# Hybrid layer: pooling, gated recurrence and convolution branches, then an MLP

A Trainium2 kernel in Tile, and a series of changes to it. Each change is traced through the code, then its result is given.

The kernel runs one layer over 256 prompt tokens and 8 sample tokens, with channels on the 128 partitions and tokens along the free dimension. Weights stream in, most of them in chunks through `raw`, and are split into `whi` and `wlo`, each with four slots, so that a product is the sum of three matmuls in `mm3`, gathered in one of eight PSUM banks of tag `acc`. The scalar engine makes most casts and the activations, the vector engine the residues and most sums and PSUM evacuations, and `gpsimd` some side work. Much of this is queued by `stage` or `later` between the matmul groups; the tracked tile dependencies order the engines. `last_group` and `end` finish the last four channel tiles: `early_mm` completes tokens 128 to 263 first, `late_rows` adds the missing products for tokens 0 to 127 into `narrow`, and the normalised output is stored in pieces.

## The inputs

The reference program's inputs, by name, type and shape:

~~~text
x_prompt: float32 [1, 256, 2048]
x_sample: float32 [8, 1, 2048]
state_pool: float32 [1, 8, 15, 512]
state_lru_conv: float32 [1, 8, 3, 1024]
state_lru_h: float32 [1, 8, 1024]
state_conf_conv: float32 [1, 8, 30, 512]
g_mix: float32 [1, 2048]
w_in: float32 [1, 2048, 3584]
w_pool_grp: float32 [1, 4, 128, 128]
pool_scale: float32 [1, 512]
w_pool_br: float32 [1, 512, 2048]
w_lru_conv: float32 [1, 4, 1024]
b_lru_conv: float32 [1, 1024]
w_lru_a: float32 [1, 8, 128, 128]
b_lru_a: float32 [1, 1024]
w_lru_x: float32 [1, 8, 128, 128]
b_lru_x: float32 [1, 1024]
lru_lambda: float32 [1, 1024]
w_lru_br: float32 [1, 1024, 2048]
w_conf_conv: float32 [1, 31, 512]
b_conf_conv: float32 [1, 512]
g_conf: float32 [1, 512]
b_conf: float32 [1, 512]
w_conf_br: float32 [1, 512, 2048]
w_gate: float32 [1, 2048, 6144]
b_gate: float32 [1, 6144]
w_out: float32 [1, 2048, 2048]
g_mlp: float32 [1, 2048]
w_up: float32 [1, 2048, 8192]
w_down: float32 [1, 8192, 2048]
g_final: float32 [2048]
~~~

## The kernel

This version passes the check below. Parts that the changes do not touch are left out, as marked.

~~~python
from contextlib import ExitStack
import numpy as np
import concourse.bass as bass
import concourse.tile as tile
from concourse import mybir
from concourse._compat import with_exitstack
from concourse.masks import make_identity
F32 = mybir.dt.float32
F32R = mybir.dt.float32r
AF = mybir.ActivationFunctionType
ALU = mybir.AluOpType
AX = mybir.AxisListType
P = 128
D = 2048
TP = 256
TS = 8
N = TP + TS
KD = D // P
EPS = 1e-6
LN_EXP = "natural_log_exp_and_others"
ROOT = "abs_reciprocal_sqrt_and_small"
GELU_C = 1.5957691216057308
GELU_K = 0.044715
_PARAMS = [("pool_scale", 4), ("w_lru_conv", 32), ("b_lru_conv", 8), ("b_lru_a", 8),
# ... lines 25 to 30 left out
NPAR = _at
TAIL = 376
S_SMALL = 4 * TAIL
S_LC, S_H = S_SMALL, S_SMALL + 256
S_IN = 1824
O_POOL, O_LC, O_CC, O_H = 1824, 1884, 1908, 2028
S_OUT = 2036
PITCH = 640
SKEW = 56
HEAD = N + 512
FIRST = 8
CH = 1024
NRAW = 6
NHI = 4
LRU_AT = ((4, 1), (4, 3), (4, 5), (4, 6))
WARM = 17
LEAD = 4
SINGLE = 16
AHEAD = 3
def first_at(c):
    return KD + c * (2 * N + CH)
# ... lines 52 to 72 left out
def hybrid_step(ctx: ExitStack, tc: tile.TileContext, first, par_in, st_in, wall, y_out, st_out):
    nc = tc.nc
    cpool = ctx.enter_context(tc.tile_pool(name="cpool", bufs=1))
    psum = ctx.enter_context(tc.tile_pool(name="psum", bufs=8, space=bass.MemoryType.PSUM))
    ctx.enter_context(tc.manual_schedule())
    def f(ap):
        return ap.bitcast(F32)
    raw = cpool.tile([P, NRAW, CH], F32, name="raw")
    whi = cpool.tile([P, NHI, CH], F32R, name="whi")
    wlo = cpool.tile([P, NHI, CH], F32R, name="wlo")
    par = cpool.tile([P, NPAR], F32, name="par")
    rstd = cpool.tile([P, N], F32, name="rstd")
    a_all = cpool.tile([P, KD * PITCH], F32R, name="A")
    b_all = [cpool.tile([P, 4 * PITCH], F32, name=f"tmp{i}", tag=f"B{i}") for i in range(4)]
    qtmp = cpool.tile([P, 8 * PITCH], F32, name="qtmp", tag="Q")
    L = cpool.tile([P, 8 * PITCH], F32R, name="L", tag="L")
    X = cpool.tile([P, KD, N], F32, name="X")
    B = [b[:, :8 * N].rearrange("p (a n) -> p a n", a=8) for b in b_all]
    G = cpool.tile([P, 24, N], F32, name="G")
    st = cpool.tile([P, S_OUT - S_SMALL], F32, name="st")
    ones = cpool.tile([P, P], F32, name="ones")
    ones_r = cpool.tile([P, P], F32R, name="ones_r")
    eps = cpool.tile([P, 1], F32, name="eps")
    sp = cpool.tile([P, 16], F32, name="sp")
    gfin = cpool.tile([P, KD], F32, name="gfin")
    def pv(name, i=None, n=1):
        a, b = PCOL[name]
        return par[:, a:b] if i is None else par[:, a + i:a + i + n]
    def part(t, k, a, n):
        at = k * PITCH + SKEW + a
        return t[:, at:at + n]
    def low(t, k):
        return part(t, k, 0, N)
    def high(t, k):
        return part(t, k, N, N)
    def both(t, k):
        return part(t, k, 0, 2 * N)
    def two_of(t, k, a):
        return t[:, k * PITCH:(k + 2) * PITCH].rearrange("p (k c) -> p k c", k=2)[:, :, SKEW + a:SKEW + a + N]
    def lows(t, k):
        return two_of(t, k, 0)
    def highs(t, k):
        return two_of(t, k, N)
    def A(k):
        return high(a_all, k) if k < KD else low(a_all, k - KD)
    def acc():
        return psum.tile([P, 512], F32, name="acc", tag="acc")
    def tokens(ps):
        return ps[:, TS:TS + N]
    side, joined = cpool.tile([P, 4, TS], F32, name="side"), []
    def join(ps, by_act):
        t = side[:, len(joined) % 4, :]
        joined.append(t)
        if by_act:
            nc.scalar.copy(t, ps[:, :TS])
        else:
            nc.vector.tensor_copy(t, ps[:, :TS])
        nc.vector.tensor_tensor(ps[:, N:N + TS], ps[:, N:N + TS], t, op=ALU.add)
# ... lines 131 to 137 left out
    def dma_pair(p):
        s = (2 * p) % NRAW
        if p >= n_pairs:
            return
        if 2 * p >= SINGLE and chunks[2 * p][3] == chunks[2 * p + 1][3] == CH:
            nc.sync.dma_start(raw[:, s:s + 2, :], wall[p - FIRST // 2].rearrange("p (a c) -> p a c", a=2))
        else:
            for h in range(2):
                if chunks[2 * p + h][3]:
                    dma_part(2 * p + h, 0, chunks[2 * p + h][3])
    def dma_part(c, a, b):
        src = wall[c // 2 - FIRST // 2, :, c % 2 * CH:] if c >= FIRST else first[:, first_at(c) + 2 * N:]
        nc.sync.dma_start(raw[:, c % NRAW, a:b], src[:, a:b])
    head = [b_all[i] for i in (1, 2)]
    gm = head[0]
    def head_at(k):
        return (KD if k < 2 else 0) + k % 2 * HEAD
    def head_x(k):
        return head[k // 2][:, head_at(k):head_at(k) + N]
    def head_w(k):
        return head[k // 2][:, head_at(k) + N:head_at(k) + HEAD]
    def dma_head(k):
        a, b = head_at(k) * (k > 0), head_at(k) + HEAD
        at = KD * (k > 1) + k // 2 * 2 * HEAD
        nc.sync.dma_start(head[k // 2][:, a:b], first[:, at + a:at + b])
    def dma_x(c):
        at = first_at(c)
        nc.sync.dma_start(X[:, 2 * c:2 * c + 2, :], first[:, at:at + 2 * N].rearrange("p (k n) -> p k n", n=N))
    def split(j, half=None):
        if j >= len(chunks) or not chunks[j][3]:
            return
        r, h, lo = raw[:, j % NRAW, :], whi[:, j % NHI, :], wlo[:, j % NHI, :]
        s = slice(0, chunks[j][3])
        if half is not None:
            s = slice(half * 512, half * 512 + 512)
        nc.scalar.copy(h[:, s], r[:, s])
        nc.vector.tensor_tensor(lo[:, s], r[:, s], f(h[:, s]), op=ALU.subtract)
    def head_half(k, h):
        s = slice(k % 2 * 512 + h * 256, k % 2 * 512 + h * 256 + 256)
        return whi[:, k // 2, s], wlo[:, k // 2, s], head_w(k)[:, h * 256:h * 256 + 256]
    def cast_head(k, h):
        hi, _, w = head_half(k, h)
        nc.scalar.copy(hi, w)
    def rest_head(k, h):
        hi, lo, w = head_half(k, h)
        nc.vector.tensor_tensor(lo, w, f(hi), op=ALU.subtract)
    ALIKE = (False, N, 2 * N), (True, N, 2 * N), (False, 0, N)
    MIXED = (False, TP, 2 * N), (True, N, 2 * N), (False, 0, TP)
    TURNED = MIXED[1], MIXED[0], MIXED[2]
    def turned(gi, c, kt, m):
        return gi >= 31 and groups[gi][2] == 16 and groups[gi][0] != groups[gi - 1][0] and 8 * c + 4 * kt + m in (0, 13)
    def mm(ps, hi, lo, x, what, start, stop=False):
        low_w, a, b = what
        o = TS + N - (b - a) if b > N else TS
        nc.tensor.matmul(ps[:, o:o + b - a], lo if low_w else hi, x[:, a:b], start=start, stop=stop,
                         skip_group_check=True)
    def mm3(ps, hi, lo, x, first, last, form):
        for k in range(3):
            mm(ps, hi, lo, x, form[k], first and k == 0, last and k == 2)
# ... lines 197 to 201 left out
    delayed = []
    def stage(q, eng, cost, fns, gap=1):
        queues[q].append([eng, cost, list(fns), gap])
    def need(q, flag):
        queues[q].append(flag)
    def mark(q, flag):
        stage(q, "none", 0.0, [lambda: done.add(flag)], 0)
    def later(n, fn):
        delayed.append((now[0] + n, fn))
# ... lines 211 to 234 left out
    def spend(**kw):
        for e, c in kw.items():
            credit[e] -= c
    def inverse_root(dst, ps, scale, t):
        nc.scalar.preload_act_table_set(LN_EXP)
        nc.scalar.activation(dst, ps, AF.Ln, bias=eps, scale=scale)
        nc.scalar.activation(dst, dst, AF.Exp, scale=-0.5)
        nc.vector.tensor_tensor(t, dst, dst, op=ALU.mult)
        nc.vector.scalar_tensor_tensor(t, ps, EPS / scale, t, op0=ALU.add, op1=ALU.mult)
        nc.vector.tensor_scalar(t, t, -0.5 * scale, 1.5, op0=ALU.mult, op1=ALU.add)
        nc.vector.tensor_tensor(dst, dst, t, op=ALU.mult)
    def total_fold(pk, tmp, total):
        up, low = slice(0, 64), slice(64, P)
        nc.scalar.copy(tmp[up], total[low])
        nc.vector.tensor_tensor(total[up], total[up], tmp[up], op=ALU.add)
        nc.scalar.copy(pk[up], total[up])
        nc.vector.tensor_tensor(pk[low], total[up], f(pk)[up], op=ALU.subtract)
        spend(act=0.8, dve=0.86)
    def ones_mm(pk):
        ps = acc()
        nc.tensor.matmul(ps[:, :N], ones_r, pk, start=True, stop=True)
        return ps
    def rms_close(pk):
        ps = ones_mm(pk)
        inverse_root(rstd, ps[:, :N], 1.0, G[:, 9, :])
        spend(dve=1.4, act=0.8)
# ... lines 261 to 277 left out
    def x_of(k):
        return head_x(k) if k < 4 else X[:, k, :]
    def x_high(k):
        if k < 2:
            nc.vector.tensor_scalar(A(k), x_of(k), gm[:, k:k + 1], None, op0=ALU.mult)
        else:
            nc.scalar.activation(A(k), x_of(k), AF.Copy, scale=gm[:, k:k + 1])
    def x_low(k):
        nc.vector.scalar_tensor_tensor(A(16 + k), x_of(k), gm[:, k:k + 1], f(A(k)),
                                       op0=ALU.mult, op1=ALU.subtract)
    def x_tile(k):
        x_high(k)
        x_low(k)
# ... lines 291 to 300 left out
        def add():
            nc.vector.tensor_tensor(sq4, sq4, t, op=ALU.add)
            spend(dve=1.25)
        if j:
            later(1, add)
    def x_sum():
        nc.vector.tensor_tensor(sq4[:, 0:2, :], sq4[:, 0:2, :], sq4[:, 2:4, :], op=ALU.add)
        nc.vector.tensor_tensor(sq4[:, 0, :], sq4[:, 0, :], sq4[:, 1, :], op=ALU.add)
        spend(dve=1.2)
        later(1, lambda: total_fold(high(L, 0), G[:, 10, :], sq4[:, 0, :]))
    def x_rms():
        rms_close(high(L, 0))
        later(1, lru_x_scale)
    def softplus():
# ... lines 315 to 333 left out
        eng.tensor_scalar(sp[:, 8:16], t2, -8.0, 0.0, op0=ALU.mult, op1=ALU.add)
    def small(at, n):
        return st[:, at - S_SMALL:at - S_SMALL + n]
    tails = [b[:, 8 * N:8 * N + TAIL] for b in b_all]
    st_lc = small(S_LC, 256).rearrange("p (c b k) -> p c b k", c=8, b=8)
    st_po = [t[:, :128].rearrange("p (b k) -> p b k", b=8) for t in tails]
    st_cc = [t[:, 128:].rearrange("p (b k) -> p b k", b=8) for t in tails]
    st_h = small(S_H, 64).rearrange("p (c b) -> p c b", c=8)
    def state_move(i, move):
        move(tails[i], slice(i * TAIL, (i + 1) * TAIL))
    XC = G[:, 0:8, :]
    W = 15 + TP
    TM, GEL, RA, _ = B
    H = RA
    l_at = []
    def LH():
        if not l_at:
            l_at.append(cpool.tile([P, 8 * PITCH], F32R, name="LH", tag="L"))
        return l_at[0]
    def two(c):
        return slice(2 * c, 2 * c + 2)
    def lru_x_copy(ct, ps):
        nc.vector.tensor_copy(CT[:, ct, :], ps[:, :N])
        spend(dve=0.42)
    def lru_x_scale():
        for d, c in ((el[:, 0:4, 3:], slice(0, TP)), (st_lc[:, 0:4, :, 3], slice(TP, N))):
            nc.vector.tensor_tensor(d, CT[:, :, c], rstd[:, None, c].to_broadcast([P, 4, d.shape[2]]), op=ALU.mult)
        spend(dve=1.4)
        lru_conv(range(4))
    def lru_x_evac(ct, ps):
        nc.vector.tensor_tensor(el[:, ct, 3:], ps[:, :TP], rstd[:, :TP], op=ALU.mult)
        nc.vector.tensor_tensor(st_lc[:, ct, :, 3], ps[:, TP:N], rstd[:, TP:], op=ALU.mult)
        spend(dve=0.5)
    def lru_conv(cts):
        w0 = PCOL["w_lru_conv"][0]
        cs = slice(cts[0], cts[0] + len(cts))
        def first(ct):
            w = w0 + 4 * ct + 3
            nc.scalar.activation(XC[:, ct, :TP], el[:, ct, 3:], AF.Identity, bias=pv("b_lru_conv", ct),
                                 scale=par[:, w:w + 1])
        def product(ct, k, dst):
            w = w0 + 4 * ct + k
            nc.scalar.activation(dst[:, ct, :TP], el[:, ct, k:k + TP], AF.Copy, scale=par[:, w:w + 1])
        def gather(src):
            nc.vector.tensor_tensor(XC[:, cs, :TP], XC[:, cs, :TP], src[:, cs, :TP], op=ALU.add)
        stage("lru", "act", 0.5, [lambda ct=ct: first(ct) for ct in cts], 0)
        for k in range(3):
            dst = (RA, GEL)[k % 2]
            stage("lru", "act", 0.5, [lambda ct=ct, k=k, d=dst: product(ct, k, d) for ct in cts], 0 if k == 0 else 1)
            if k:
                stage("lru", "dve", 1.25, [lambda d=(RA, GEL)[1 - k % 2]: gather(d)], 0)
        stage("lru", "dve", 1.25, [lambda: gather(RA)])
    def lru_conv_sample():
        tmp = CT.rearrange("p c n -> p (c n)")[:, :256].rearrange("p (c b k) -> p c b k", c=8, b=8)
        xs = XC[:, :, TP:N]
        def products():
            wb = pv("w_lru_conv").rearrange("p (c k) -> p c k", c=8)[:, :, None, :].to_broadcast([P, 8, 8, 4])
            nc.gpsimd.tensor_tensor(tmp, st_lc, wb, op=ALU.mult)
            nc.gpsimd.tensor_copy(small(O_LC, 24).rearrange("p (c k) -> p c k", c=8), el[:, :, TP:TP + 3])
        def sums():
            nc.vector.tensor_reduce(xs, tmp, op=ALU.add, axis=AX.X)
            nc.vector.tensor_tensor(xs, xs, pv("b_lru_conv")[:, :, None].to_broadcast([P, 8, 8]), op=ALU.add)
        stage("lru", "pool", 1.0, [products])
        stage("lru", "dve", 0.5, [sums])
    def stage_split(q, n, hi, lo, x, gap=1):
        stage(q, "act", 0.65, [lambda i=i: nc.scalar.copy(hi(i), x(i)) for i in range(n)])
        stage(q, "dve", 0.71, [lambda i=i: nc.vector.tensor_tensor(lo(i), x(i), f(hi(i)), op=ALU.subtract)
                               for i in range(n)], gap)
    def lru_gate_mm(ct, c, j):
        assert "xc" in done
        hi, lo = whi[:, c % NHI, :], wlo[:, c % NHI, :]
        out = []
        for t in range(2):
            s = slice((2 * j + t) * P, (2 * j + t + 1) * P)
            ps = acc()
            mm3(ps, hi[:, s], lo[:, s], both(L, ct), True, True, ALIKE)
            out.append(ps)
        nc.scalar.activation(RA[:, ct, :], tokens(out[0]), AF.Sigmoid, bias=pv("b_lru_a", ct))
        nc.scalar.activation(TM[:, ct, :], tokens(out[1]), AF.Sigmoid, bias=pv("b_lru_x", ct))
        spend(act=1.0)
        if ct % 2:
            def times():
                nc.vector.tensor_tensor(XC[:, ct - 1:ct + 1, :], XC[:, ct - 1:ct + 1, :], TM[:, ct - 1:ct + 1, :],
                                        op=ALU.mult)
                spend(dve=0.71)
            later(1, times)
    def lru_tail():
        S = []
        def scratch():
            scr = cpool.tile([P, 8 * PITCH], F32, name="lscr", tag="L")
            S.append(scr[:, :8 * N].rearrange("p (a n) -> p a n", a=8))
        def tanh(ct):
            nc.scalar.activation(TM[:, ct, :], RA[:, ct, :], AF.Tanh, scale=sp[:, ct:ct + 1])
        def decay(ct):
            nc.scalar.activation(RA[:, ct, :], RA[:, ct, :], AF.Exp, scale=sp[:, 8 + ct:9 + ct])
        def reset():
            nc.gpsimd.memset(TM[:, :, 0:1], 1.0)
            nc.gpsimd.memset(RA[:, :, 0:1], 0.0)
        def root(c):
            if not S:
                scratch()
            nc.scalar.activation(S[0][:, two(c), :], TM[:, two(c), :], AF.Sqrt)
        def wide(c, dst, x):
            nc.vector.scalar_tensor_tensor(dst[:, two(c), :], RA[:, two(c), :], 1.0, x[:, two(c), :],
                                           op0=ALU.add, op1=ALU.mult)
        def a_of(c):
            nc.vector.tensor_scalar(TM[:, two(c), :], TM[:, two(c), :], -1.0, 1.0, op0=ALU.mult, op1=ALU.add)
        def times(c):
            nc.vector.tensor_tensor(RA[:, two(c), :], RA[:, two(c), :], XC[:, two(c), :], op=ALU.mult)
        def scan(ct):
            nc.vector.tensor_tensor_scan(H[:, ct, :TP], TM[:, ct, :TP], RA[:, ct, :TP], 0.0,
                                         op0=ALU.mult, op1=ALU.add)
        def sample():
            hs = H[:, :, TP:N]
            nc.gpsimd.tensor_tensor(TM[:, :, TP:N], TM[:, :, TP:N], st_h, op=ALU.mult)
            nc.gpsimd.tensor_tensor(hs, hs, TM[:, :, TP:N], op=ALU.add)
            nc.gpsimd.tensor_copy(st_h, hs)
            nc.gpsimd.tensor_copy(small(O_H, 8), H[:, :, TP - 1])
# ... lines 452 to 463 left out
    def gel_evac(ct, ps):
        assert "conv" in done
        nc.vector.tensor_tensor(GEL[:, ct, :], ps[:, :N], rstd, op=ALU.mult)
        spend(dve=0.4)
    def gelu(c0):
        cs = (c0, c0 + 1)
        def times(c, dst, t):
            nc.vector.tensor_tensor(dst[:, two(c), :], dst[:, two(c), :], t[:, two(c), :], op=ALU.mult)
        def act(c, src, func, **kw):
            nc.scalar.activation(TM[:, two(c), :], src[:, two(c), :], func, **kw)
        stage("lru", "act", 0.65, [lambda c=c: act(c, GEL, AF.Square) for c in cs], 0)
# ... lines 475 to 479 left out
    CT = G[:, 12:16, :]
    SG = G[:, 16:20, :]
    VC = G[:, 20:24, :]
    def cb_evac(ct, ps):
        nc.vector.tensor_tensor(SG[:, ct, :], ps[:, :N], rstd, op=ALU.mult)
        spend(dve=0.43)
        if ct == 3:
            later(1, lambda: nc.scalar.activation(SG, SG, AF.Sigmoid))
            later(2, scaled)
    def scaled():
        nc.vector.tensor_tensor(SG, SG, rstd[:, None, :].to_broadcast([P, 4, N]), op=ALU.mult)
        spend(dve=1.25)
    def ca_evac(ct, ps):
        nc.vector.tensor_tensor(vext[:, ct, 30:], ps[:, :TP], SG[:, ct, :TP], op=ALU.mult)
        nc.vector.tensor_tensor(st_cc[ct][:, :, 30], ps[:, TP:N], SG[:, ct, TP:], op=ALU.mult)
        spend(dve=0.5)
    def conf():
        wc = PCOL["w_conf_conv"][0]
        g4 = range(4)
        def start(ct):
            nc.scalar.activation(VC[:, ct, :TP], vext[:, ct, 30:], AF.Identity, bias=pv("b_conf_conv", ct),
                                 scale=par[:, wc + 31 * ct + 30:wc + 31 * ct + 31])
        def product(ct, k, dst):
            w = wc + 31 * ct + k
            nc.scalar.activation(dst[:, ct, :TP], vext[:, ct, k:k + TP], AF.Copy, scale=par[:, w:w + 1])
        def gather(src):
            nc.vector.tensor_tensor(VC[:, :, :TP], VC[:, :, :TP], src[:, :, :TP], op=ALU.add)
        tmp = CT.rearrange("p c n -> p (c n)")[:, :992].rearrange("p (c b k) -> p c b k", c=4, b=8)
        vs = VC[:, :, TP:N]
        def products():
            wb = pv("w_conf_conv").rearrange("p (c k) -> p c k", c=4)[:, :, None, :].to_broadcast([P, 4, 8, 31])
            for ct in g4:
                nc.gpsimd.tensor_tensor(tmp[:, ct], st_cc[ct], wb[:, ct], op=ALU.mult)
            nc.gpsimd.tensor_copy(small(O_CC, 120).rearrange("p (c k) -> p c k", c=4), vext[:, :, TP:TP + 30])
        def sums():
            nc.vector.tensor_reduce(vs, tmp, op=ALU.add, axis=AX.X)
            nc.vector.tensor_tensor(vs, vs, pv("b_conf_conv")[:, :, None].to_broadcast([P, 4, 8]), op=ALU.add)
        def total(src):
            nc.gpsimd.tensor_tensor(CT[:, 0:2, :], src[:, 0:2, :], src[:, 2:4, :], op=ALU.add)
            nc.gpsimd.tensor_tensor(CT[:, 0, :], CT[:, 0, :], CT[:, 1, :], op=ALU.add)
        kept = []
        def mean():
            kept.append(ones_mm(high(Q(), 4)))
        def halves():
            total_fold(high(Q(), 4), CT[:, 1, :], CT[:, 0, :])
        def wide(i):
            return CT[:, i, None, :].to_broadcast([P, 2, N])
        def act(ct):
            nc.scalar.activation(SG[:, ct, :], VC[:, ct, :], AF.Sigmoid, bias=pv("b_conf", ct), scale=pv("g_conf", ct))
        def affine(ct):
            nc.vector.tensor_scalar(VC[:, ct, :], VC[:, ct, :], pv("g_conf", ct), pv("b_conf", ct),
                                    op0=ALU.mult, op1=ALU.add)
        def mul(ct):
            nc.gpsimd.tensor_tensor(VC[:, ct, :], VC[:, ct, :], SG[:, ct, :], op=ALU.mult)
# ... lines 534 to 541 left out
        stage(q, "dve", 1.25, [lambda: gather(SG)])
        stage(q, "pool", 2.0, [lambda: total(VC)], 2)
        stage(q, "none", 0.0, [halves], 2)
        stage(q, "none", 0.0, [mean])
        stage(q, "act", 0.4, [lambda: nc.scalar.activation(CT[:, 2, :], kept[0][:, :N], AF.Copy, scale=4.0)])
        stage(q, "dve", 0.62, [lambda c=c: nc.vector.tensor_tensor(VC[:, two(c), :], VC[:, two(c), :], wide(2),
                                                                   op=ALU.subtract) for c in range(2)])
        stage(q, "act", 0.55, [lambda c=c: nc.scalar.activation(SG[:, two(c), :], VC[:, two(c), :], AF.Square)
                               for c in range(2)])
        stage(q, "pool", 2.0, [lambda: total(SG)], 2)
        stage(q, "none", 0.0, [halves], 2)
        stage(q, "none", 0.0, [mean])
# ... lines 554 to 556 left out
        mark(q, "normed")
        stage(q, "act", 0.45, [lambda ct=ct: act(ct) for ct in g4])
        stage(q, "dve", 0.3, [lambda ct=ct: affine(ct) for ct in g4])
        stage(q, "pool", 0.7, [lambda ct=ct: mul(ct) for ct in g4])
        mark(q, "swished")
        stage_split(q, 2, lambda c: highs(Q(), 4 + 2 * c), lambda c: lows(Q(), 4 + 2 * c),
                    lambda c: VC[:, 2 * c:2 * c + 2, :])
        mark(q, "conf")
    def pool_evac(gi, ps):
        nc.vector.tensor_tensor(pext[:, gi, 15:], ps[:, :TP], rstd[:, :TP], op=ALU.mult)
        nc.vector.tensor_tensor(st_po[gi][:, :, 15], ps[:, TP:N], rstd[:, TP:], op=ALU.mult)
        spend(dve=0.5)
    Sa = qtmp[:, 0:4 * W].rearrange("p (g n) -> p g n", g=4)
    Sb = qtmp[:, 4 * W:7 * W].rearrange("p (g n) -> p g n", g=3)
    DU = G[:, 8:12, :]
    q_at = []
    def Q():
        if not q_at:
            q_at.append(cpool.tile([P, 8 * PITCH], F32R, name="Q", tag="Q"))
        return q_at[0]
    def pooling():
        def part(i, g0):
            return (pext, Sa, Sb, Sa, Sb)[i][:, g0 - (i in (2, 4)):, :]
        def add(i):
            lo = 1 << i
            dst, src = part(i + 1, i), part(i, i)
            nc.gpsimd.tensor_tensor(dst[:, :, 2 * lo - 1:], src[:, :, 2 * lo - 1:], src[:, :, lo - 1:W - lo],
                                    op=ALU.add)
        def rows():
            nc.gpsimd.tensor_copy(small(O_POOL, 60).rearrange("p (c k) -> p c k", c=4),
                                  pext[:, :, TP:TP + 15])
        def diff(gi):
            w = 2 << gi
            s = part(gi + 1, gi)[:, 0, 15:]
            d = DU[:, gi, :]
            u = pext[:, gi, 15:]
            nc.vector.scalar_tensor_tensor(d[:, 16:TP], s[:, 16:], 1.0 / w, u[:, 16:], op0=ALU.mult, op1=ALU.subtract)
            nc.vector.scalar_tensor_tensor(s[:, :16], pv("count"), 1.0 / w, s[:, :16], op0=ALU.max, op1=ALU.mult)
            nc.vector.tensor_tensor(d[:, :16], s[:, :16], u[:, :16], op=ALU.subtract)
            us = st_po[gi][:, :, 15]
            nc.vector.tensor_reduce(d[:, TP:N], st_po[gi][:, :, 16 - w:], op=ALU.add, axis=AX.X)
            nc.vector.scalar_tensor_tensor(d[:, TP:N], d[:, TP:N], 1.0 / w, us, op0=ALU.mult, op1=ALU.subtract)
        stage("pool", "pool", 2.0, [lambda i=i: add(i) for i in range(4)])
        stage("pool", "pool", 0.3, [rows], 0)
        stage("pool", "dve", 0.8, [lambda gi=gi: diff(gi) for gi in range(4)])
        stage_split("pool", 2, lambda c: highs(Q(), 2 * c), lambda c: lows(Q(), 2 * c), lambda c: DU[:, 2 * c:2 * c + 2, :])
        mark("pool", "pool")
    def grp_mm(c):
        assert "pool" in done
        hi, lo = whi[:, c % NHI, :], wlo[:, c % NHI, :]
        for gi in range(4):
            s = slice(gi * P, (gi + 1) * P)
            ps = acc()
            mm3(ps, hi[:, s], lo[:, s], both(Q(), gi), True, True, ALIKE)
            nc.scalar.activation(DU[:, gi, :], tokens(ps), AF.Copy, scale=pv("pool_scale", gi))
        stage_split("pool", 2, lambda c: highs(Q(), 2 * c), lambda c: lows(Q(), 2 * c), lambda c: DU[:, 2 * c:2 * c + 2, :])
        mark("pool", "grp")
    M = []
    def bpart(k):
        if not M:
            M.extend(cpool.tile([P, 4 * PITCH], F32R, name=f"xn2{i}", tag=f"B{i}") for i in range(4))
        return M[k // 4], k % 4
    def gate_tile(br, g, m):
        if br == 2:
            return G[:, 4 * g + m, :]
        if br and g % 2:
            return GEL[:, m, :]
        return G[:, g % 2 * 8 + br * 4 + m, :]
    def partial(k):
        return (TM if k < 8 else RA)[:, k % 8, :]
    def gate_evac(br, g, m, ps):
        assert {"b_term", "grp"} <= done and (br != 1 or g % 2 == 0 or "lru" in done) and ("conf" in done or br < 2 or g < 3)
        t = gate_tile(br, g, m)
        nc.vector.tensor_tensor(t, ps[:, :N], rstd, op=ALU.mult)
        def rest():
            nc.scalar.activation(t, t, AF.Sigmoid, bias=pv("b_gate", br * 16 + g * 4 + m))
            spend(act=0.5)
        spend(dve=0.43)
        later(1 + m // 2, rest)
    def branch_evac(br, g, m, ps):
        assert "grp" in done and (br < 1 or "lru" in done) and (br < 2 or "conf" in done)
        t = gate_tile(br, g, m)
        k = g * 4 + m
# ... lines 640 to 644 left out
        if br == 2:
            nc.gpsimd.tensor_tensor(t, t, partial(k), op=ALU.add)
            spend(pool=0.8)
            later_split(A(k), A(16 + k), t, 3, 1)
    def later_split(hi, lo, x, n, gap):
        def one():
            nc.scalar.copy(hi, x)
            spend(act=0.4)
        def other():
            nc.vector.tensor_tensor(lo, x, f(hi), op=ALU.subtract)
            spend(dve=0.35)
        later(n, one)
        later(n + gap, other)
    sq2 = G[:, 20, :]
    def out_evac(m, whole):
        into_x(m, whole)
        spend(dve=0.4)
        hi, lo = high(*bpart(m)), low(*bpart(m))
        def one():
            nc.scalar.activation(hi, X[:, m, :], AF.Copy, scale=pv("g_mlp", m))
            square_add(m)
            spend(act=0.8)
        def other():
            nc.vector.scalar_tensor_tensor(lo, X[:, m, :], pv("g_mlp", m), f(hi),
                                           op0=ALU.mult, op1=ALU.subtract)
            spend(dve=0.35)
        later(m % 4 // 2, one)
        later(m % 4 // 2 + 1, other)
        if m == KD - 1:
            later(4, lambda: total_fold(high(LH(), 0), G[:, 10, :], sq2))
            later(6, lambda: rms_close(high(LH(), 0)))
    def square_add(m):
        t = sq2 if m == 0 else G[:, 21 + m % 3, :]
        nc.scalar.activation(t, X[:, m, :], AF.Square)
        if m:
            nc.gpsimd.tensor_tensor(sq2, sq2, t, op=ALU.add)
    def hid(q, k):
        if q % 2 == 0:
            return a_all, k
        return (LH() if k < 8 else Q()), k % 8
    def up_evac(q, m, ps):
        hi, lo = high(*hid(q, m)), low(*hid(q, m))
        t = G[:, m % 8, :]
        nc.vector.scalar_tensor_tensor(t, ps[:, :N], 0.0, rstd, op0=ALU.max, op1=ALU.mult)
        spend(dve=0.4)
        def one():
            nc.scalar.activation(t, t, AF.Square)
            nc.scalar.copy(hi, t)
            spend(act=0.8)
        def other():
            nc.vector.tensor_tensor(lo, t, f(hi), op=ALU.subtract)
            spend(dve=0.35)
        later(1 + m % 4 // 2, one)
        later(2 + m % 4 // 2, other)
    ident = G[:, 12, :P]
    EARLY, NE = slice(P, N), N - P
    LATE = slice(0, P)
    wide, narrow = {}, []
    squares = {KD - 2: G[:, 23, :], KD - 1: G[:, 11, :]}
    def apart(x):
        return x.rearrange("p (h n) -> p h n", h=2)
    def early_mm(ps, hi, lo, x, first, last):
        o = ps[:, :N + NE]
        both_sums = bass.AP(o.tensor, o.offset, [o.ap[0], [N, 2], [1, NE]])
        nc.tensor.matmul(both_sums, hi, apart(x)[:, :, EARLY], start=first, stop=False, skip_group_check=True)
        nc.tensor.matmul(ps[:, NE:NE + N], lo, x[:, N:], start=False, stop=last, skip_group_check=True)
    def late_mm(h, hi, x, first, last):
        to = apart(narrow[h][:, :2 * P])
        nc.tensor.matmul(to, hi, apart(x)[:, :, LATE], start=first, stop=last, skip_group_check=True)
    def plus(m, s, ps):
        nc.vector.tensor_tensor(X[:, m, s], X[:, m, s], ps, op=ALU.add)
    def gain(m, s):
        nc.scalar.activation(X[:, m, s], X[:, m, s], AF.Copy, scale=gfin[:, m:m + 1])
    def last_group(i, c, rhs, fn):
        t, k0 = c // 2, c % 2 * 8
        m = KD - 4 + t
        if k0 == 0:
            wide[t] = acc()
        ps = wide[t]
        for k in range(k0, k0 + 8):
            s = slice((k - k0) * P, (k - k0 + 1) * P)
            hi, lo = whi[:, i % NHI, s], wlo[:, i % NHI, s]
            if c < 5:
                mm3(ps[:, P:] if t == 2 else ps, hi, lo, rhs(k), k == 0, k == 15, MIXED)
            else:
                early_mm(ps, hi, lo, rhs(k), k == 0, k == 15)
        if c % 2 and t < 2:
            fn(t, ps)
        elif c == 5:
            plus(m, slice(0, N), ps[:, NE:NE + N])
            plus(m, EARLY, ps[:, :NE])
            nc.scalar.activation(squares[m][:, EARLY], X[:, m, EARLY], AF.Square)
            nc.gpsimd.tensor_tensor(sq2[:, EARLY], sq2[:, EARLY], squares[m][:, EARLY], op=ALU.add)
            gain(m, EARLY)
        elif c == 7:
            end(i, rhs)
    def end(i, rhs):
        m, fac, tn = KD - 1, G[:, 10, :], G[:, 9, :]
        unit = {}
        out = [cpool.tile([P, 4 * PITCH], F32, name=f"y{h}", tag=f"B{h}") for h in range(2)]
        narrow.extend((acc(), acc()))
        early, late = acc(), acc()
        def early_sum(t, k):
            nc.tensor.matmul(early[:, :NE], ones, t[:, EARLY], start=k == 0, stop=k == 1)
        def late_sum(t, k):
            nc.tensor.matmul(late[:, :1], t[:, LATE], ones[:, :1], start=k == 0, stop=k == 2)
        def late_rows(c, a, b):
            for k in range(a, b):
                at = (i + c - 7) % NHI
                late_mm(c // 2 - 2, whi[:, at, k * P:(k + 1) * P], rhs(c % 2 * 8 + k), c < 7 and k == 0,
                        c != 6 and k == 7)
        def root(dst, ps):
            nc.scalar.activation(dst, ps, AF.Abs_reciprocal_sqrt, bias=0.0)
        def early_factor():
            s, r, t = early[:, :NE], rstd[:, EARLY], tn[:, EARLY]
            nc.vector.tensor_tensor(t, s, r, op=ALU.mult)
            nc.vector.tensor_tensor(t, t, r, op=ALU.mult)
            nc.vector.scalar_tensor_tensor(fac[:, EARLY], t, -3.0, r, op0=ALU.add, op1=ALU.mult)
        def late_factor():
            r, t = rstd[:, 0:1], tn[:, 0:1]
            nc.vector.scalar_tensor_tensor(t, late[:, :1], r, r, op0=ALU.mult, op1=ALU.mult)
            nc.vector.scalar_tensor_tensor(fac[:, 0:1], t, -3.0, r, op0=ALU.add, op1=ALU.mult)
        def early_out(a, n):
            to = out[1][:, a * NE:(a + n) * NE]
            nc.vector.tensor_tensor(to.rearrange("p (k n) -> p k n", k=n), X[:, a:a + n, EARLY],
                                    fac[:, None, EARLY].to_broadcast([P, n, NE]), op=ALU.mult)
            nc.sync.dma_start(y_out[:, D + a * NE:D + (a + n) * NE], to)
        def turn(a, n):
            u = unit[a] = acc()
            for k in range(n):
                nc.tensor.transpose(u[:, k * P:(k + 1) * P], X[:, a + k, LATE], ident)
        def late_out(eng, a, n):
            to, ps, by = out[0][:, a * P:(a + n) * P], unit[a][:, :n * P], fac[:, 0:1]
            if eng is nc.vector:
                nc.vector.tensor_scalar(to, ps, by, None, op0=ALU.mult)
            else:
                nc.scalar.activation(to, ps, AF.Copy, scale=by)
            nc.sync.dma_start(y_out[:, a * P:(a + n) * P], to)
        ps = wide[3]
        early_sum(sq2, 0)
        plus(m, EARLY, ps[:, N:N + NE])
        plus(m, EARLY, ps[:, :NE])
        x = X[:, m, EARLY]
        nc.vector.tensor_tensor(squares[m][:, EARLY], x, x, op=ALU.mult)
        gain(m, EARLY)
        plus(m, LATE, ps[:, NE:NE + P])
        late_rows(5, 0, 8)
        late_rows(6, 0, 2)
        early_sum(squares[m], 1)
        root(rstd[:, EARLY], early[:, :NE])
        for h in range(2):
            plus(m - 1, LATE, narrow[0][:, h * P:(h + 1) * P])
        nc.scalar.activation(squares[m - 1][:, LATE], X[:, m - 1, LATE], AF.Square)
        gain(m - 1, LATE)
        early_factor()
        early_out(0, 2)
        early_out(2, 4)
        late_rows(6, 2, 8)
        late_rows(7, 0, 8)
        late_sum(sq2, 0)
        late_sum(squares[m - 1], 1)
        turn(0, 4)
        for h in range(2):
            plus(m, LATE, narrow[1][:, h * P:(h + 1) * P])
        nc.scalar.activation(squares[m][:, LATE], X[:, m, LATE], AF.Square)
        gain(m, LATE)
        late_sum(squares[m], 2)
        early_out(6, 4)
        early_out(10, 4)
        turn(4, 4)
        root(rstd[:, 0:1], late[:, :1])
        late_factor()
        early_out(14, 2)
        late_out(nc.scalar, 0, 4)
        turn(8, 4)
        late_out(nc.vector, 4, 4)
        turn(12, 4)
        late_out(nc.scalar, 8, 4)
        late_out(nc.vector, 12, 4)
    def add_side(m, whole):
        x = X[:, m, TP:]
        nc.vector.tensor_tensor(x, x, whole[:, :TS], op=ALU.add)
    def into_x(m, whole):
        nc.vector.tensor_tensor(X[:, m, :], X[:, m, :], tokens(whole), op=ALU.add)
        add_side(m, whole)
    def down_evac(q, m, whole):
        into_x(m, whole)
        spend(dve=0.4)
        if q == 3:
            def rest():
                square_add(m)
                if m == 0:
                    nc.gpsimd.tensor_scalar(sq2, sq2, 1.0, EPS * D / P, op0=ALU.mult, op1=ALU.add)
                nc.scalar.activation(X[:, m, :], X[:, m, :], AF.Copy, scale=gfin[:, m:m + 1])
            later(0 if m >= KD - 4 else 1 + m % 4 // 2, rest)
    def group(gi):
        name, k0, _, m = groups[gi]
        if name == "w_in":
            def rhs(i):
                return both(a_all, i)
# ... lines 845 to 885 left out
    def by_operand(i, kt, rhs, pss):
        x = rhs(2 * i + kt)
        for k in (0, 2, 1):
            for m in range(4):
                s = slice(kt * 512 + m * P, kt * 512 + (m + 1) * P)
                mm(pss[m], whi[:, i % NHI, s], wlo[:, i % NHI, s], x, ALIKE[k], i == kt == k == 0)
    def tile_mm(i, c, kt, m, rhs, pss, stop, form=MIXED):
        s = slice(kt * 512 + m * P, kt * 512 + (m + 1) * P)
        mm3(pss[m], whi[:, i % NHI, s], wlo[:, i % NHI, s], rhs(2 * c + kt), c == 0 and kt == 0, stop,
            form)
# ... lines 896 to 977 left out
def _vec(a):
    return a.reshape(-1, P).T
def _taps(a):
    k, c = a.shape
    return a.reshape(k, c // P, P).transpose(2, 1, 0).reshape(P, -1)
def _rows(a, pad):
    b, r, c = a.shape
    out = np.zeros((P, c // P, b, r + pad), a.dtype)
    out[..., :r] = a.reshape(b, r, c // P, P).transpose(3, 2, 0, 1)
    return out.reshape(P, -1)
# ... lines 988 to 1007 left out
def kernel(**inputs):
    import concourse.bacc as _bacc
    from concourse.bass_utils import run_bass_kernel_spmd as _run
    a = {n: np.asarray(v) for n, v in inputs.items()}
    tok = np.concatenate([a["x_prompt"][0], a["x_sample"][:, 0]], 0)
    count = np.array([1.0 / (t + 1) for t in range(16)], np.float32)
    par = []
    for n, _ in _PARAMS:
        if n == "count":
            par.append(np.broadcast_to(count, (P, 16)))
        elif n in ("w_lru_conv", "w_conf_conv"):
            par.append(_taps(a[n][0]))
        else:
            par.append(_vec(a[n].reshape(-1)))
    par = np.ascontiguousarray(np.concatenate(par, 1))
    big = np.concatenate([_rows(a["state_pool"][0], 1).reshape(P, 4, -1),
                          _rows(a["state_conf_conv"][0], 1).reshape(P, 4, -1)], 2).reshape(P, -1)
    st = np.ascontiguousarray(np.concatenate([big, _rows(a["state_lru_conv"][0], 1),
                                              _rows(a["state_lru_h"][0][:, None, :], 0)], 1))
    wall = _stream({n: a[n][0] for n in ("w_in", "w_pool_grp", "w_pool_br", "w_lru_a", "w_lru_x", "w_lru_br",
                                         "w_conf_br", "w_gate", "w_out", "w_up", "w_down")})
    x = list(tok.reshape(N, KD, P).transpose(1, 2, 0))
    w = wall[:FIRST // 2].reshape(FIRST // 2, P, 2, 2, 512).transpose(0, 2, 3, 1, 4).reshape(KD, P, 512)
    first = [_vec(a["g_mix"][0])]
    for k in range(4):
        first += [x[k], w[k]]
    for k in range(4, KD, 2):
        first += [x[k], x[k + 1], w[k], w[k + 1]]
    first = np.ascontiguousarray(np.concatenate(first, 1))
    wall = np.ascontiguousarray(wall[FIRST // 2:])
    nc = _bacc.Bacc("TRN2", target_bir_lowering=False, num_devices=1, dynamic_dma_scratch_size=1024)
    arrays = {"first_dram": first, "par_dram": par, "st_dram": st, "wall_dram": wall}
    args = [nc.dram_tensor(n, v.shape, mybir.dt.from_np(v.dtype), kind="ExternalInput").ap()
            for n, v in arrays.items()]
    args.append(nc.dram_tensor("y_dram", (P, 2 * D + KD * TS), F32, kind="ExternalOutput").ap())
    args.append(nc.dram_tensor("so_dram", (P, S_OUT), F32, kind="ExternalOutput").ap())
    with tile.TileContext(nc) as tc:
        hybrid_step(tc, *args)
    r = _run(nc, [arrays], core_ids=[0])
    y, so = r.results[0]["y_dram"], r.results[0]["so_dram"]
    rest = y[:, D:].reshape(P, KD, N - P).transpose(2, 1, 0).reshape(N - P, D)
    yp = np.ascontiguousarray(np.concatenate([y[:, :D], rest[:TP - P]]))[None]
    ys = np.ascontiguousarray(rest[TP - P:])[:, None]
    tails = so[:, :S_SMALL].reshape(P, 4, TAIL)
    def rows_s(v, c, k):
        v = v.reshape(P, c, TS, k)[..., 1:]
        return np.ascontiguousarray(v.transpose(2, 3, 1, 0).reshape(1, TS, k - 1, c * P))
    def rows_p(at, c, k):
        v = so[:, at:at + c * k].reshape(P, c, k)
        return np.ascontiguousarray(v.transpose(2, 1, 0).reshape(1, 1, k, c * P))
    h_s = np.ascontiguousarray(so[:, S_H:S_H + 64].reshape(P, 8, TS).transpose(2, 1, 0).reshape(1, TS, 1024))
    h_p = np.ascontiguousarray(so[:, O_H:O_H + 8].T.reshape(1, 1, 1024))
    return (yp, ys, rows_p(O_POOL, 4, 15), rows_p(O_LC, 8, 3), h_p, rows_p(O_CC, 4, 30),
            rows_s(tails[:, :, :128], 4, 16), rows_s(so[:, S_LC:S_LC + 256], 8, 4), h_s, rows_s(tails[:, :, 128:], 4, 31))
~~~

## The check

Each version is built for the chip and then run in the instruction-level simulator with its race detector on. The run must end, and the outputs must be finite and agree with the reference within bounds. A version can fail by a data race (a PSUM bank conflict among them), a semaphore race, a deadlock, NaN or inf, wrong values, a read of memory that it has not written, or a refusal by the build. The simulator fills memory that was never written with NaN and refuses most reads of bytes that still belong to an earlier tile. Tile gives a tile its slot at its first write; tiles of one tag take their slots in the order in which the code first writes them, while other ready work may be reordered; a deadlock over slots is found when the kernel is built.

## Change 1, to the kernel above

This one passes the check and is taken as given; a later change starts from it.

~~~diff
--- before.py
+++ after.py
@@ -373,27 +373,27 @@
                                  scale=par[:, w:w + 1])
         def product(ct, k, dst):
             w = w0 + 4 * ct + k
-            nc.scalar.activation(dst[:, ct, :TP], el[:, ct, k:k + TP], AF.Copy, scale=par[:, w:w + 1])
+            nc.scalar.activation(dst[:, ct - cts[0], :TP], el[:, ct, k:k + TP], AF.Copy, scale=par[:, w:w + 1])
         def gather(src):
-            nc.vector.tensor_tensor(XC[:, cs, :TP], XC[:, cs, :TP], src[:, cs, :TP], op=ALU.add)
+            nc.vector.tensor_tensor(XC[:, cs, :TP], XC[:, cs, :TP], src[:, :, :TP], op=ALU.add)
+        terms = RA[:, cs], GEL[:, cs], G[:, 16:20, :]
         stage("lru", "act", 0.5, [lambda ct=ct: first(ct) for ct in cts], 0)
         for k in range(3):
-            dst = (RA, GEL)[k % 2]
-            stage("lru", "act", 0.5, [lambda ct=ct, k=k, d=dst: product(ct, k, d) for ct in cts], 0 if k == 0 else 1)
+            stage("lru", "act", 0.5, [lambda ct=ct, k=k: product(ct, k, terms[k]) for ct in cts], 0 if k == 0 else 1)
             if k:
-                stage("lru", "dve", 1.25, [lambda d=(RA, GEL)[1 - k % 2]: gather(d)], 0)
-        stage("lru", "dve", 1.25, [lambda: gather(RA)])
+                stage("lru", "dve", 1.25, [lambda k=k: gather(terms[k - 1])], 0)
+        stage("lru", "dve", 1.25, [lambda: gather(terms[2])])
     def lru_conv_sample():
         tmp = CT.rearrange("p c n -> p (c n)")[:, :256].rearrange("p (c b k) -> p c b k", c=8, b=8)
         xs = XC[:, :, TP:N]
         def products():
             wb = pv("w_lru_conv").rearrange("p (c k) -> p c k", c=8)[:, :, None, :].to_broadcast([P, 8, 8, 4])
-            nc.gpsimd.tensor_tensor(tmp, st_lc, wb, op=ALU.mult)
+            nc.vector.tensor_tensor(tmp, st_lc, wb, op=ALU.mult)
             nc.gpsimd.tensor_copy(small(O_LC, 24).rearrange("p (c k) -> p c k", c=8), el[:, :, TP:TP + 3])
         def sums():
             nc.vector.tensor_reduce(xs, tmp, op=ALU.add, axis=AX.X)
             nc.vector.tensor_tensor(xs, xs, pv("b_lru_conv")[:, :, None].to_broadcast([P, 8, 8]), op=ALU.add)
-        stage("lru", "pool", 1.0, [products])
+        stage("lru", "dve", 0.4, [products])
         stage("lru", "dve", 0.5, [sums])
     def stage_split(q, n, hi, lo, x, gap=1):
         stage(q, "act", 0.65, [lambda i=i: nc.scalar.copy(hi(i), x(i)) for i in range(n)])
@@ -580,7 +580,7 @@
         def add(i):
             lo = 1 << i
             dst, src = part(i + 1, i), part(i, i)
-            nc.gpsimd.tensor_tensor(dst[:, :, 2 * lo - 1:], src[:, :, 2 * lo - 1:], src[:, :, lo - 1:W - lo],
+            nc.vector.tensor_tensor(dst[:, :, 2 * lo - 1:], src[:, :, 2 * lo - 1:], src[:, :, lo - 1:W - lo],
                                     op=ALU.add)
         def rows():
             nc.gpsimd.tensor_copy(small(O_POOL, 60).rearrange("p (c k) -> p c k", c=4),
@@ -596,8 +596,10 @@
             us = st_po[gi][:, :, 15]
             nc.vector.tensor_reduce(d[:, TP:N], st_po[gi][:, :, 16 - w:], op=ALU.add, axis=AX.X)
             nc.vector.scalar_tensor_tensor(d[:, TP:N], d[:, TP:N], 1.0 / w, us, op0=ALU.mult, op1=ALU.subtract)
-        stage("pool", "pool", 2.0, [lambda i=i: add(i) for i in range(4)])
+        need("pool", "xc")
         stage("pool", "pool", 0.3, [rows], 0)
+        for i in range(4):
+            stage("pool", "dve", 1.3 - 0.3 * i, [lambda i=i: add(i)])
         stage("pool", "dve", 0.8, [lambda gi=gi: diff(gi) for gi in range(4)])
         stage_split("pool", 2, lambda c: highs(Q(), 2 * c), lambda c: lows(Q(), 2 * c), lambda c: DU[:, 2 * c:2 * c + 2, :])
         mark("pool", "pool")
@@ -724,7 +726,7 @@
         for k in range(k0, k0 + 8):
             s = slice((k - k0) * P, (k - k0 + 1) * P)
             hi, lo = whi[:, i % NHI, s], wlo[:, i % NHI, s]
-            if c < 5:
+            if c < 4 or c == 4 and k < 4:
                 mm3(ps[:, P:] if t == 2 else ps, hi, lo, rhs(k), k == 0, k == 15, MIXED)
             else:
                 early_mm(ps, hi, lo, rhs(k), k == 0, k == 15)
@@ -751,8 +753,8 @@
         def late_rows(c, a, b):
             for k in range(a, b):
                 at = (i + c - 7) % NHI
-                late_mm(c // 2 - 2, whi[:, at, k * P:(k + 1) * P], rhs(c % 2 * 8 + k), c < 7 and k == 0,
-                        c != 6 and k == 7)
+                late_mm(c // 2 - 2, whi[:, at, k * P:(k + 1) * P], rhs(c % 2 * 8 + k), (c, k) in ((4, 4), (6, 0)),
+                        c % 2 == 1 and k == 7)
         def root(dst, ps):
             nc.scalar.activation(dst, ps, AF.Abs_reciprocal_sqrt, bias=0.0)
         def early_factor():
@@ -788,10 +790,11 @@
         nc.vector.tensor_tensor(squares[m][:, EARLY], x, x, op=ALU.mult)
         gain(m, EARLY)
         plus(m, LATE, ps[:, NE:NE + P])
-        late_rows(5, 0, 8)
-        late_rows(6, 0, 2)
+        late_rows(4, 4, 8)
+        late_rows(5, 0, 5)
         early_sum(squares[m], 1)
         root(rstd[:, EARLY], early[:, :NE])
+        late_rows(5, 5, 8)
         for h in range(2):
             plus(m - 1, LATE, narrow[0][:, h * P:(h + 1) * P])
         nc.scalar.activation(squares[m - 1][:, LATE], X[:, m - 1, LATE], AF.Square)
@@ -799,7 +802,7 @@
         early_factor()
         early_out(0, 2)
         early_out(2, 4)
-        late_rows(6, 2, 8)
+        late_rows(6, 0, 8)
         late_rows(7, 0, 8)
         late_sum(sq2, 0)
         late_sum(squares[m - 1], 1)
~~~

## Change 2, to the kernel above

~~~diff
--- before.py
+++ after.py
@@ -698,7 +698,7 @@
         later(2 + m % 4 // 2, other)
     ident = G[:, 12, :P]
     EARLY, NE = slice(P, N), N - P
-    LATE = slice(0, P)
+    LATE, TURNED_EARLY = slice(0, P), slice(P, 2 * P)
     wide, narrow = {}, []
     squares = {KD - 2: G[:, 23, :], KD - 1: G[:, 11, :]}
     def apart(x):
@@ -724,7 +724,7 @@
         for k in range(k0, k0 + 8):
             s = slice((k - k0) * P, (k - k0 + 1) * P)
             hi, lo = whi[:, i % NHI, s], wlo[:, i % NHI, s]
-            if c < 5:
+            if c < 4 or c == 4 and k < 4:
                 mm3(ps[:, P:] if t == 2 else ps, hi, lo, rhs(k), k == 0, k == 15, MIXED)
             else:
                 early_mm(ps, hi, lo, rhs(k), k == 0, k == 15)
@@ -751,8 +751,8 @@
         def late_rows(c, a, b):
             for k in range(a, b):
                 at = (i + c - 7) % NHI
-                late_mm(c // 2 - 2, whi[:, at, k * P:(k + 1) * P], rhs(c % 2 * 8 + k), c < 7 and k == 0,
-                        c != 6 and k == 7)
+                late_mm(c // 2 - 2, whi[:, at, k * P:(k + 1) * P], rhs(c % 2 * 8 + k), (c, k) in ((4, 4), (6, 0)),
+                        c % 2 == 1 and k == 7)
         def root(dst, ps):
             nc.scalar.activation(dst, ps, AF.Abs_reciprocal_sqrt, bias=0.0)
         def early_factor():
@@ -764,22 +764,31 @@
             r, t = rstd[:, 0:1], tn[:, 0:1]
             nc.vector.scalar_tensor_tensor(t, late[:, :1], r, r, op0=ALU.mult, op1=ALU.mult)
             nc.vector.scalar_tensor_tensor(fac[:, 0:1], t, -3.0, r, op0=ALU.add, op1=ALU.mult)
-        def early_out(a, n):
-            to = out[1][:, a * NE:(a + n) * NE]
-            nc.vector.tensor_tensor(to.rearrange("p (k n) -> p k n", k=n), X[:, a:a + n, EARLY],
-                                    fac[:, None, EARLY].to_broadcast([P, n, NE]), op=ALU.mult)
-            nc.sync.dma_start(y_out[:, D + a * NE:D + (a + n) * NE], to)
-        def turn(a, n):
-            u = unit[a] = acc()
+        def by_channel(at, a, n, s):
+            to = out[1][:, at:at + n * (s.stop - s.start)].rearrange("p (k n) -> p k n", k=n)
+            nc.vector.tensor_tensor(to, X[:, a:a + n, s], fac[:, None, s].to_broadcast(list(to.shape)), op=ALU.mult)
+        def store(h, a, b):
+            nc.sync.dma_start(y_out[:, h * D + a:h * D + b], out[h][:, a:b])
+        def early_out(at, a, n):
+            by_channel(at * NE, a, n, EARLY)
+            store(1, at * NE, (at + n) * NE)
+        def turn(a, n, s=LATE):
+            u = unit[s.start, a] = acc()
             for k in range(n):
-                nc.tensor.transpose(u[:, k * P:(k + 1) * P], X[:, a + k, LATE], ident)
-        def late_out(eng, a, n):
-            to, ps, by = out[0][:, a * P:(a + n) * P], unit[a][:, :n * P], fac[:, 0:1]
+                nc.tensor.transpose(u[:, k * P:(k + 1) * P], X[:, a + k, s], ident)
+        def by_token(eng, to, a, n, s=LATE):
+            ps, by = unit[s.start, a][:, :n * P], fac[:, s.start // P:s.start // P + 1]
             if eng is nc.vector:
                 nc.vector.tensor_scalar(to, ps, by, None, op0=ALU.mult)
             else:
                 nc.scalar.activation(to, ps, AF.Copy, scale=by)
-            nc.sync.dma_start(y_out[:, a * P:(a + n) * P], to)
+        def late_out(eng, a, n):
+            by_token(eng, out[0][:, a * P:(a + n) * P], a, n)
+            store(0, a * P, (a + n) * P)
+        def across():
+            u = acc()
+            nc.tensor.transpose(u[:, :P], fac[:, TURNED_EARLY], ident)
+            return u
         ps = wide[3]
         early_sum(sq2, 0)
         plus(m, EARLY, ps[:, N:N + NE])
@@ -788,34 +797,45 @@
         nc.vector.tensor_tensor(squares[m][:, EARLY], x, x, op=ALU.mult)
         gain(m, EARLY)
         plus(m, LATE, ps[:, NE:NE + P])
-        late_rows(5, 0, 8)
-        late_rows(6, 0, 2)
+        late_rows(4, 4, 8)
+        late_rows(5, 0, 5)
         early_sum(squares[m], 1)
         root(rstd[:, EARLY], early[:, :NE])
+        late_rows(5, 5, 8)
         for h in range(2):
             plus(m - 1, LATE, narrow[0][:, h * P:(h + 1) * P])
         nc.scalar.activation(squares[m - 1][:, LATE], X[:, m - 1, LATE], AF.Square)
         gain(m - 1, LATE)
         early_factor()
-        early_out(0, 2)
-        early_out(2, 4)
-        late_rows(6, 2, 8)
+        early_out(0, 0, 2)
+        early_out(2, 2, 4)
+        late_rows(6, 0, 8)
         late_rows(7, 0, 8)
+        column = across()
+        turn(8, 4, TURNED_EARLY)
         late_sum(sq2, 0)
         late_sum(squares[m - 1], 1)
-        turn(0, 4)
+        turn(0, 2)
+        nc.scalar.copy(fac[:, 1:2], column[:, 0:1])
+        to = out[1][:, 12 * NE + 4 * TS:12 * NE + 4 * TS + 512]
+        by_token(nc.scalar, to, 8, 4, TURNED_EARLY)
+        store(1, 12 * NE + 4 * TS, D + KD * TS)
         for h in range(2):
             plus(m, LATE, narrow[1][:, h * P:(h + 1) * P])
-        nc.scalar.activation(squares[m][:, LATE], X[:, m, LATE], AF.Square)
-        gain(m, LATE)
+        x = X[:, m, LATE]
+        nc.vector.tensor_tensor(squares[m][:, LATE], x, x, op=ALU.mult)
         late_sum(squares[m], 2)
-        early_out(6, 4)
-        early_out(10, 4)
+        early_out(6, 6, 2)
+        by_channel(8 * NE, 12, 4, EARLY)
+        by_channel(12 * NE, 8, 4, slice(TP, N))
+        store(1, 8 * NE, 12 * NE + 4 * TS)
+        turn(2, 2)
         turn(4, 4)
         root(rstd[:, 0:1], late[:, :1])
+        gain(m, LATE)
         late_factor()
-        early_out(14, 2)
-        late_out(nc.scalar, 0, 4)
+        late_out(nc.vector, 0, 2)
+        late_out(nc.scalar, 2, 2)
         turn(8, 4)
         late_out(nc.vector, 4, 4)
         turn(12, 4)
@@ -1045,7 +1065,13 @@
         hybrid_step(tc, *args)
     r = _run(nc, [arrays], core_ids=[0])
     y, so = r.results[0]["y_dram"], r.results[0]["so_dram"]
-    rest = y[:, D:].reshape(P, KD, N - P).transpose(2, 1, 0).reshape(N - P, D)
+    early, ch = np.empty((N - P, KD, P), y.dtype), y[:, D:]
+    for k, a in [(k, k) for k in range(8)] + [(k, k - 4) for k in range(12, KD)]:
+        early[:, k] = ch[:, a * (N - P):(a + 1) * (N - P)].T
+    at = 12 * (N - P)
+    early[P:, 8:12] = ch[:, at:at + 4 * TS].reshape(P, 4, TS).transpose(2, 1, 0)
+    early[:P, 8:12] = ch[:, at + 4 * TS:].reshape(P, 4, P)
+    rest = early.reshape(N - P, D)
     yp = np.ascontiguousarray(np.concatenate([y[:, :D], rest[:TP - P]]))[None]
     ys = np.ascontiguousarray(rest[TP - P:])[:, None]
     tails = so[:, :S_SMALL].reshape(P, 4, TAIL)
~~~

The change splits chunk 4 between `mm3` and `early_mm`, and writes the early prompt tokens of four channel tiles token-major through `TURNED_EARLY` transposes. Two things are to be checked: whether `fac[:, 1:2]` holds the turned early factors without overwriting a value still needed, and whether the regions of `out[1]` are filled before each `store` and match the host's unpacking into `early`.

`fac` is `G[:, 10, :]`. `early_factor()` writes its columns 128 to 263, `late_factor()` column 0, and the copy of `column[:, 0:1]` column 1, which `by_token` reads for `TURNED_EARLY`. `early_sum` uses `ones` as stationary operand, so each partition of `fac[:, TURNED_EARLY]` holds the same row. Its transpose puts the factor of token 128 + j on partition j, where `turn(8, 4, TURNED_EARLY)` puts that token. `across()` follows `early_factor()` and the copy precedes `by_token`, so the tracked dependencies order them.

In `out[1]`, columns 0 to 1087 hold tiles 0 to 7, 1088 to 1631 tiles 12 to 15, 1632 to 1663 the samples of tiles 8 to 11, and 1664 to 2175 their token-major rows. Every `store` follows the writers of its range; `store(1, 8 * NE, 12 * NE + 4 * TS)` follows both `by_channel` calls.

The host reads tiles from 12 up at `k - 4`, transposes the 32 sample columns, and takes the last 512 untransposed. `late_rows(4, 4, 8)`, started at `(4, 4)`, supplies what `early_mm` leaves out of chunk 4; the four slots of `whi` hold chunks 4 to 7.

Verdict: it passes the check.

Result: the version passed the check.

## Change 3, on top of change 1

~~~diff
--- before.py
+++ after.py
@@ -753,8 +753,8 @@
         def late_rows(c, a, b):
             for k in range(a, b):
                 at = (i + c - 7) % NHI
-                late_mm(c // 2 - 2, whi[:, at, k * P:(k + 1) * P], rhs(c % 2 * 8 + k), (c, k) in ((4, 4), (6, 0)),
-                        c % 2 == 1 and k == 7)
+                late_mm(c // 2 - 2, whi[:, at, k * P:(k + 1) * P], rhs(c % 2 * 8 + k), c < 7 and k == 0,
+                        c != 6 and k == 7)
         def root(dst, ps):
             nc.scalar.activation(dst, ps, AF.Abs_reciprocal_sqrt, bias=0.0)
         def early_factor():
~~~

The change makes `late_rows` choose its start flag by `c < 7 and k == 0` and its stop flag by `c != 6 and k == 7`, with the calls unchanged. Two things are to be checked: whether the first matmul into `narrow[0]` clears the written-bits of its bank, and whether no later start flag falls inside the accumulation over `late_rows(4, 4, 8)` and the rows of chunk 5.

`late_rows(4, 4, 8)` is the first `late_rows` call in `end` and writes `narrow[0]`, since `4 // 2 - 2` is 0. For `k` 4 to 7 the term `c < 7 and k == 0` is false, so these four matmuls carry no start flag. `narrow[0]` is a new `acc()` tile in one of the eight banks that earlier `acc` tiles used; matmuls issued by `mm` set the bits of columns 8 to 271 there. By the Trainium skill's PSUM page a matmul with the start flag clears those bits, and one without it adds where a bit is set. The matmul of `(4, 4)` covers columns 0 to 255, so it reads bytes that still belong to the earlier tile, and the simulator refuses that read.

At `(5, 0)` the start flag is true and the target is again `narrow[0]`. That clears the bits and overwrites the sum of rows 4 to 7, a second fault. It is issued after the unstarted matmul, so the read is met first. On a chip the restart would drop the stale sum along with the four rows, and the values would be wrong.

Verdict: it reads memory that it has not written, or goes out of bounds.

Result: the version read memory that it had not written, or went out of bounds.

~~~text
RuntimeError: Attempt to read data for psum tensor acc_14661 (id: 294) accessed memory that's potentially conflicting with
  - acc_14221 (line 119, id: 287)
~~~

## Change 4, to the kernel above

~~~diff
--- before.py
+++ after.py
@@ -751,8 +751,8 @@
         def late_rows(c, a, b):
             for k in range(a, b):
                 at = (i + c - 7) % NHI
-                late_mm(c // 2 - 2, whi[:, at, k * P:(k + 1) * P], rhs(c % 2 * 8 + k), c < 7 and k == 0,
-                        c != 6 and k == 7)
+                late_mm(c // 2 - 2, whi[:, at, k * P:(k + 1) * P], rhs(c % 2 * 8 + k), (c, k) in ((4, 4), (6, 0)),
+                        c % 2 == 1 and k == 7)
         def root(dst, ps):
             nc.scalar.activation(dst, ps, AF.Abs_reciprocal_sqrt, bias=0.0)
         def early_factor():
~~~

The change makes `late_rows` start a sum at `(4, 4)` and `(6, 0)` and stop it at `k == 7` of an odd `c`, with its calls unchanged. Two things are to be checked: whether the first call that writes `narrow[0]` carries a start flag, and whether the stop flags fall on the last matmul into `narrow[0]` and `narrow[1]`.

In `end`, `late_rows(5, 0, 8)` is the first `late_rows` call, and `5 // 2 - 2` sends it to `narrow[0]`. The pair `(5, 0)` is not in `((4, 4), (6, 0))`, and the printed calls use `c` 5, 6 and 7, so all eight matmuls into `narrow[0]` go without a start flag. The tile comes from `acc()`, whose eight banks earlier tiles have filled; matmuls by `mm` left the bits of columns 8 to 271 set. The Trainium skill's PSUM page states that such a matmul accumulates where the bit is set. The matmul of `(5, 0)` over columns 0 to 255 therefore reads what an earlier tile owns, which the simulator refuses.

The stop flag is true at `(5, 7)` and `(7, 7)`, the last matmuls into `narrow[0]` and `narrow[1]`, and `narrow[1]` is started at `(6, 0)`. That place holds.

A chip would be harmed too: eight products would be added to a stale sum, and `plus(m - 1, LATE, ...)` would carry it into channel tile 14 of `X`.

Verdict: it reads memory that it has not written, or goes out of bounds.

Result: the version read memory that it had not written, or went out of bounds.

~~~text
RuntimeError: Attempt to read data for psum tensor acc_14665 (id: 294) accessed memory that's potentially conflicting with
  - acc_14221 (line 119, id: 287)
~~~

## Change 5, to the kernel above

~~~diff
--- before.py
+++ after.py
@@ -724,7 +724,7 @@
         for k in range(k0, k0 + 8):
             s = slice((k - k0) * P, (k - k0 + 1) * P)
             hi, lo = whi[:, i % NHI, s], wlo[:, i % NHI, s]
-            if c < 5:
+            if c < 4 or c == 4 and k < 4:
                 mm3(ps[:, P:] if t == 2 else ps, hi, lo, rhs(k), k == 0, k == 15, MIXED)
             else:
                 early_mm(ps, hi, lo, rhs(k), k == 0, k == 15)
~~~

The change sends rows 4 to 7 of chunk 4 through `early_mm` instead of `mm3`, with the calls of `late_rows` unchanged. Two things are to be checked: whether every product of those rows with the `LATE` tokens reaches `X[:, m - 1, LATE]`, and whether `early_mm` adds to the columns of `wide[2]` that `mm3` began and the `plus` calls read.

For a row, `early_mm` issues two matmuls. The first takes `hi` with `apart(x)[:, :, EARLY]`, tokens 128 to 263 of both halves; the second takes `lo` with `x[:, N:]`, the high half of all tokens. The products of `hi` with both halves of tokens 0 to 127 are left for `late_mm`. The calls that reach `narrow[0]` are `late_rows(5, 0, 8)` alone, which uses `rhs(8)` to `rhs(15)`; the calls with `c` 6 and 7 go to `narrow[1]`. So for `rhs(4)` to `rhs(7)` the `hi` products enter neither `wide[2]` nor `narrow[0]`, and `X[:, 14, LATE]` lacks a quarter of this group's 16 row tiles in those products.

In `wide[2]`, `mm3` writes from column 128, with tokens at 136 to 399. `early_mm` adds at 264 to 399 and 136 to 399, and its low run is 0 to 135, where 128 to 135 are the samples in both. Columns 0 to 127 have clear bits after the start at `k == 0`, so their first write overwrites. That place holds, but tokens 0 to 127 come out wrong.

Verdict: it gives wrong values.

Result: the version gave wrong values.

~~~text
output 0 (1, 256, 2048): relative error 4.216e-02 (under 2e-2 is asked for); farthest at (0, 10, 1844): 1.2591352462768555 for 0.19620172679424286
output 1 (8, 1, 2048): relative error 9.044e-07 (under 2e-2 is asked for); farthest at (4, 0, 901): 1.2446119785308838 for 1.2446085214614868
output 2 (1, 1, 15, 512): relative error 8.274e-07 (under 2e-2 is asked for); farthest at (0, 0, 1, 234): -1.9396986961364746 for -1.9397052526474
output 3 (1, 1, 3, 1024): relative error 8.557e-07 (under 2e-2 is asked for); farthest at (0, 0, 2, 1006): 2.479991912841797 for 2.47999906539917
output 4 (1, 1, 1024): relative error 2.092e-06 (under 2e-2 is asked for); farthest at (0, 0, 87): 0.9727314114570618 for 0.9727201461791992
[cut]
~~~
